# A change to a kernel

A Trainium2 kernel in raw Bass. Each change is traced through the code before it is run; then its result is given, and at the end why.

## The inputs

From the reference program:

~~~python
D_MODEL = 1024
BATCH = 1
SEQ = 256
DEPTH = 2
N_MEM = 256
HEAD_DIM = 64
SWA_HEADS = 8
SWA_KV_HEADS = 2
SWA_GROUP = SWA_HEADS // SWA_KV_HEADS
WINDOW = 128
SB_HEADS = 8
SB_BLOCK = 128
HGRN_HEAD_DIM = 128
HGRN_HEADS = D_MODEL // HGRN_HEAD_DIM
HGRN_CHUNK = 32
XA_HEADS = 4
XA_HEAD_DIM = D_MODEL // XA_HEADS
D_FF = 128 * ((8 * D_MODEL // 3 + 127) // 128)
CONV_WIDTH = 3
ROPE_THETA = 10000.0
EPS = 1e-6
N_EVEN = (DEPTH + 1) // 2
N_ODD = DEPTH // 2
SWA_Q_W = SWA_HEADS * HEAD_DIM
SWA_KV_W = SWA_KV_HEADS * HEAD_DIM
SB_W = SB_HEADS * HEAD_DIM
AB_IN = SWA_Q_W + 2 * SWA_KV_W + 3 * SB_W
AB_OUT = SWA_Q_W + SB_W
N_MIXERS = 2
POOL_WINDOWS = (2, 4, 8, 16)
POOL_GROUPS = len(POOL_WINDOWS)
POOL_GROUP_DIM = D_MODEL // POOL_GROUPS
N_HEADS = 16
N_KV_GROUPS = 4
HEADS_PER_GROUP = N_HEADS // N_KV_GROUPS
HEAD_DIM_2 = D_MODEL // N_HEADS
Q_DIM = N_HEADS * HEAD_DIM_2
KV_DIM = N_KV_GROUPS * HEAD_DIM_2
N_BRANCHES = 3
CMP_STRIDE = 16
CMP_BLOCK = 2 * CMP_STRIDE
def setup_inputs(seed=0):
    out = dict(first_inputs(seed))
    for name, value in second_inputs(seed + 1).items():
        if name != "x":
            out[name + "_2"] = value
    return out
def setup_inputs(seed=0):
    import zlib
    import numpy as np
    out = dict(_drawn_inputs(seed))
    spreads = {}
    factors = {'norm_cross': 8.0,
     'norm_mem': 5.31,
     'swa_q_norm': 5.954,
     'swa_k_norm': 7.579,
     'hgrn_o_norm': 3.441,
     'xa_q_norm': 8.0,
     'xa_k_norm': 7.681,
     'nsa_pe_k_2': 23.017,
     'nsa_pe_v_2': 3.737,
     'swa_sinks': 8.0}
    for name, (base, spread) in spreads.items():
        noise = np.random.default_rng([zlib.crc32(name.encode()), seed]).standard_normal(out[name].shape)
        drawn = base * np.exp(spread * noise) if base else spread * noise
        out[name] = __import__('jax').numpy.asarray(drawn.astype(out[name].dtype))
    for name, factor in factors.items():
        out[name] = (out[name] * factor).astype(out[name].dtype)
    return out
~~~

## The kernel

This version passes the check below. Parts that the changes do not touch are left out, as marked.

~~~python
from contextlib import ExitStack
import concourse.bass as bass
import numpy as np
from concourse import mybir
F32 = mybir.dt.float32
F32R = mybir.dt.float32r
I32 = mybir.dt.int32
U32 = mybir.dt.uint32
ALU = mybir.AluOpType
ACT = mybir.ActivationFunctionType
AX = mybir.AxisListType.X
P = 128
T = 256
D = 1024
NB = D // P
# ... lines 16 to 24 left out
HALF = MOE_FF // 2
# ... lines 26 to 84 left out
def build(nc, stream, x_in, mem_in, pos_in, params, consts, stage_consts, w1_in, out):
    ctx = ExitStack()
    with ctx:
# ... lines 88 to 96 left out
        def over(name, first, cols, dt=F32, skip=0):
            return nc.alloc_sbuf_tensor_at(name, [P, cols], dt, offset=placed[first] + skip * 4)
# ... lines 99 to 104 left out
        hh = sb("hh", NB * BLK, F32R)
# ... lines 106 to 127 left out
        ps = ctx.enter_context(nc.psum_tensor("ps", [P, 8, 512], F32))
# ... lines 129 to 140 left out
        def banks(b, n=2):
            return ps[:, b:b + n, :].rearrange("p b c -> p (b c)")
# ... lines 143 to 263 left out
        few_x_hi = sem("few_x_hi")
# ... lines 265 to 278 left out
        gathered_ps = sem("gathered_ps")
        gathered = sem("gathered")
# ... lines 281 to 310 left out
        CMP_LANE = 66
        CMP_COLS = (20 * BLK, 24 * BLK)
        CMP_V = Wc(8192, P)
        CMP_P = Wc(8704, 1024)
        CMP_PT = Wc(9728, 1024)
        HG_D = [hg_d0[:, :], hg_d1[:, :], hf[:, :]]
        HG_ROUNDS = ["diag", 7, 0, 1, 2, 3, 4, 5, 6]
        HG_OUT = [W((2 * s + 8) if s < 4 else (2 * s - 8 if s < 8 else 2 * s), 2) for s in range(16)]
        SCORE_BANK = (0, 6)
        ident = ident_r[:, :].bitcast(F32)
        halves = lambda t, half: t.rearrange("p (n t) -> p n t", t=2 * half)
        hg_tiles = lambda t: t.rearrange("p (h n t) -> p h n t", h=8, n=2)
        HG_A = W(40, 12).rearrange("p (h n t) -> p h n t", h=8, n=3)
        SB_T = [Wc(4608 + 1024 * i, 1024) for i in range(4)]
        SB_Z = [sb_z[:, 1024 * i:1024 * (i + 1)] for i in range(3)] + [W(14, 4)]
        def place(kind, h):
            return (h % 2) * 2 + h // 2
        def sb_bank(u):
            return 2 + 2 * (u % 2)
        def key_tiles(kind, qt):
            return 1 if kind != "xa" and qt == 0 else 2
        HI_AT = {0: 0, 2: 1, 3: 2, 4: 3, "hg": 4, 6: 5, 7: 6, "pool": 7, "ln0": 8, "ln1": 9}
        POOL_PAD = 16
        def pool_sums(i):
            return Wc(4352 * i, NB * (POOL_PAD + BLK)).rearrange("p (b t) -> p b t", b=NB)
        def xa_bank(pair):
            return 4 + 2 * pair
        def mem_hi(c):
            return alo[:, c * BLK:(c + 1) * BLK]
        def mem_lo(c):
            return alo[:, (8 + c) * BLK:(9 + c) * BLK] if c < 6 else ahi[:, (2 + c) * BLK:(3 + c) * BLK]
        def units(kind):
            if kind == "swa":
                return [(g, qt, 0) for g in range(2) for qt in range(2)]
            if kind == "nsa":
                return [(g, qt, br) for g in range(4) for qt in range(2) for br in range(2)]
            assert False, kind
        def score_scale(kind):
            return 256 ** -0.5 if kind == "xa" else 64 ** -0.5
        def o_bank(kind, o):
            return 4 + o % 2
        def hi_at(g, odd=0):
            return (g + odd * PER_EXPERT) % DEPTH
        def at_least(eng, s, value):
            if not (isinstance(value, int) and value <= 0):
                eng.wait_ge(s, value)
        def source_of(g):
            p = g - PHASES["nsa_in"].g
            if 0 <= p < len(NSA_SLOTS):
                return PHASES["nsa_in"].g + NSA_SLOTS[p]
            for layer in range(2):
                s = g - PHASES[f"kv{layer}"].g
                if 4 <= s < 12:
                    return g + 4 if s < 8 else g - 4
            s = g - PHASES["hg_in"].g
# ... lines 366 to 371 stand in the diff
                    body(pair * 2 + odd, odd)
        def wait_lo(eng, g, e=0):
            eng.wait_ge(lo_ready[g % RAWS], e * (PER_EXPERT // RAWS) + (g // RAWS + 1))
        def few_flag(eng):
            eng.wait_ge(few_ready, 1)
            return eng.value_load(few[0:1, 0:1]) > 0
        @block.sync
        def _(sp):
            sp.dma_start(x[:, :], x_in).then_inc(x_loaded, 16)
            sp.dma_start(const[:, :], consts).then_inc(params_loaded, 16)
            sp.dma_start(par[:, :], params).then_inc(params_loaded, 16)
            sp.dma_start(Wc(10752, 256).bitcast(I32), pos_in).then_inc(positions_loaded, 16)
            for k in range(RAWS):
                sp.dma_start(raw[k][:, :], stream[k]).then_inc(raw_loaded[k], 16)
            def load(g, source):
                sp.wait_ge(slot_used, g + (1 - RAWS))
                sp.dma_start(raw[g % RAWS][:, :], stream[source]).then_inc(raw_loaded[g % RAWS], 16)
            def expert_slot(g):
                part, s = divmod(g - FIRST, HALF + HALF // 2)
                return (g - s % 2, s % 2) if s < HALF else (g, None)
            for g in range(RAWS, FIRST):
                load(g, source_of(g))
            with sp.Fori(0, EXPERTS) as e:
                for g in range(FIRST, FIRST + PER_EXPERT):
                    sp.wait_ge(slot_used, e * PER_EXPERT + (g + 1 - RAWS))
                    at, half = expert_slot(g)
                    to = raw[g % RAWS]
                    if half is None:
                        sp.dma_start(to[:, :], stream[e * PER_EXPERT + at]).then_inc(raw_loaded[g % RAWS], 16)
                    else:
                        two = stream[bass.ds(e * PER_EXPERT + at, 2)].rearrange("two p (b h x) -> p b two h x", b=2, h=2)
                        sp.dma_start(to[:, :].rearrange("p (b two x) -> p b two x", b=2, two=2), two[:, :, :, half]).then_inc(
                            raw_loaded[g % RAWS], 16)
            for g in range(SLOTS, STREAM):
                load(g, g)
            for c in range(QUARTERS):
                sp.wait_ge(x_ready, QUARTERS * 3 + c + 1)
                sp.dma_start(out[:, c * 512:(c + 1) * 512], x[:, c * 512:(c + 1) * 512]).then_inc(out_stored, 16)
            for k in range(RAWS):
                last = max(g for g in range(STREAM) if g % RAWS == k)
                sp.wait_ge(raw_loaded[k], 16 * (last // RAWS + 1))
            sp.wait_ge(out_stored, 16 * QUARTERS)
        @block.gpsimd
        def _(pool):
            def split_lo(g, e=0, odd=0):
                pool.wait_ge(hi_ready, e * PER_EXPERT + (g + 1))
                nc.gpsimd.tensor_tensor(wlo[g % RAWS][:, :], raw[g % RAWS][:, :], whi[hi_at(g, odd)][:, :].bitcast(F32),
                                        ALU.subtract).then_inc(lo_ready[g % RAWS], 1)
            for n, b0 in enumerate((12, 16)):
                pool.wait_ge(nsa_roped, 5 + n)
                for half in range(2):
                    there, here = slice(64 * half, 64 * half + 64), slice(64 - 64 * half, 128 - 64 * half)
                    pool.dma_start(W(28 + 2 * n, 2)[there, :], W(b0, 2)[here, :]).then_inc(keys_swapped, 16)
            with pool.If(few_flag(pool)):
                pass
# ... lines 427 to 432 left out
        def _(act):
# ... lines 434 to 438 left out
            def split_hi(g, e=0, odd=0):
# ... lines 440 to 442 left out
                nc.scalar.activation(whi[hi_at(g, odd)][:, :], raw[g % RAWS][:, :], ACT.Copy).then_inc(hi_ready, 1)
# ... lines 444 to 455 left out
            def round_quarter(c, src):
                nc.scalar.activation(hh[:, c * 512:(c + 1) * 512], src[:, c * 512:(c + 1) * 512], ACT.Copy).then_inc(hi_done, 1)
# ... lines 458 to 481 left out
            def exponentials(kind, u, nk, bank):
                act.wait_ge(negmax_ready, u + 1)
                probs, s0, scores = PROBS[u % 3], STATS[u % 3], banks(bank)
# ... lines 485 to 491 left out
            def softmax_act(kind, u0, between=None):
# ... lines 493 to 497 left out
                for step in range(len(us) + 2):
                    if step < len(us):
                        exponentials(kind, u0 + step, P * key_tiles(kind, us[step][1]), SCORE_BANK[(u0 + step) % 2])
                    if step >= 2:
# ... lines 502 to 505 left out
                        nc.scalar.activation(r3(PT[u % 2], 4)[:, :, 0:nk], r3(banks(2), 4)[:, :, 0:nk], ACT.Copy).then_inc(pt_copied, 1)
# ... lines 507 to 531 left out
            def xa_act(layer, before):
# ... lines 533 to 543 left out
                def head_rstd_of(n, block, bank, banks_read):
                    act.wait_ge(xa_sums, 3 * layer + n)
                    r = W(block, 2 * banks_read)
                    link(nc.scalar.activation(r, banks(bank, banks_read), ACT.Ln, scale=1.0 / 256, bias=C("eps6")))
                    nc.scalar.activation(r, r, ACT.Exp, scale=-0.5).then_inc(xa_rstd, 1)
                def keep_values(j, bank=3):
                    act.wait_ge(v_turned, 2 + 4 * layer + j)
                    nc.scalar.activation(r3(W(24, 8), 2)[:, :, j * 256:(j + 1) * 256], r3(ps[:, bank, :], 2), ACT.Copy).then_inc(v_copied, 1)
                def keep_turned(pair):
                    u = u0 + pair
                    act.wait_ge(pt_ready, u + 1)
                    nc.scalar.activation(PT[u % 2], banks(xa_bank(pair)), ACT.Copy).then_inc(pt_copied, 1)
# ... lines 556 to 590 left out
            def swa_rstd():
                act.wait_ge(head_sums, 1)
                link(nc.scalar.activation(W(23, 5), banks(3, 3)[:, 0:5 * BLK], ACT.Ln, scale=1.0 / 64, bias=C("eps6")))
# ... lines 594 to 640 left out
            for s in range(hg.n):
                if s >= 8:
                    act.wait_ge(slot_used, hg.g + s + 1)
                    act.wait_ge(banks_drained, hg.e + s)
                    nc.scalar.activation(HG_OUT[s], ps[:, (hg.g + s) % BANKS, :], ACT.Copy).then_inc(banks_drained, 1)
# ... lines 646 to 650 left out
                if s == 9:
                    act.wait_ge(hg_s, 3)
                    nc.scalar.activation(HG_A[:, :, 1, :], r3(banks(4), 8), ACT.Copy).then_inc(hg_a, 1)
                if 6 <= s <= 13 and s != 8:
                    decay_factors(s - 4 if s < 8 else s - 5)
                if 10 <= s <= 13:
                    j = s - 10
                    act.wait_ge(hg_turned, j + 1)
                    nc.scalar.activation(r3(hg_values[:, :], 2)[:, :, j * 256:(j + 1) * 256], r3(ps[:, 3, :], 2), ACT.Copy).then_inc(hg_kept, 1)
# ... lines 660 to 694 left out
            for g in range(QUARTERS):
                act.wait_ge(acc_drained, QUARTERS + g + 1)
                nc.scalar.activation(pool_sums(1)[:, 2 * g:2 * g + 2, POOL_PAD:POOL_PAD + 1], xb(2 * g, 2).rearrange("p (b t) -> p b t", b=2)[:, :, 0:1],
                                     ACT.Copy).then_inc(pool_first, 1)
            for g in range(QUARTERS):
                act.wait_ge(pool_mixed, g + 1)
                round_quarter(g, hf)
                nc.scalar.activation(x[:, g * 512:(g + 1) * 512], x[:, g * 512:(g + 1) * 512], ACT.Copy, scale=ALPHA).then_inc(pool_scaled, 1)
# ... lines 703 to 716 left out
                                     bias=small[:, 281:282]).then_inc(cmp_silu, 1)
                load_exp()
            def cmp_exponentials():
                act.wait_ge(cmp_shifted, 1)
                rows = CMP_P.rearrange("p (a c) -> p a c", c=32)[:, :, 0:NCMP]
                nc.scalar.activation(rows, rows, ACT.Exp).then_inc(cmp_exp, 1)
            def cmp_probs_kept():
                act.wait_ge(cmp_turned, 1)
                nc.scalar.activation(CMP_PT, banks(5), ACT.Copy).then_inc(cmp_ready, 1)
            split_phase("nsa_in", {2: branch_gates, 4: cmp_hidden_silu, 7: cmp_exponentials, 8: cmp_probs_kept})
            act.wait_ge(v_turned, 10)
            nc.scalar.activation(W(24, 2), ps[:, 4, :], ACT.Copy)
            act.wait_ge(v_turned, 11)
            nc.scalar.activation(W(26, 2), ps[:, 3, :], ACT.Copy).then_inc(v_copied, 1)
            softmax_act("nsa", NSA_U)
            split_phase("nsa_out")
            layer_norm_act(2)
            act.wait_ge(top2_diff, 1)
            nc.scalar.activation(small[:, 504:506], small[:, 504:506], ACT.Exp).then_inc(top2_exp, 1)
            act.wait_ge(x_turned, 1)
            nc.scalar.activation(FEW_TOK_HI, banks(3, 4), ACT.Copy).then_inc(x_tokens, 1)
            def few_keep_hi(e, q):
                act.wait_ge(few_turned, e * HALF + (q + 1))
                nc.scalar.activation(few_act(ahi, q), ps[:, 7, 0:2 * P], ACT.Copy).then_inc(few_act_hi, 1)
            def few_keep_y(e):
                act.wait_ge(slot_used, e * PER_EXPERT + (FIRST + PER_EXPERT))
                at_least(act, spread_out, e * 2)
                nc.scalar.activation(FEW_Y_HI, banks(3), ACT.Identity, scale=slot_weight(e)).then_inc(y_hi, 1)
            def few_keep_give(half):
                act.wait_ge(spread_ps, half + 1)
                nc.scalar.activation(few_r[:, FEW_GIVE + 1024 * half:FEW_GIVE + 1024 * (half + 1)], banks(5), ACT.Copy).then_inc(spread_ready, 1)
            def few_expert(e):
                for part in range(2):
                    gu, down = PHASES[f"moe_gu{part}"], PHASES[f"moe_down{part}"]
                    for s in range(gu.n):
                        q = part * (HALF // 2) + s // 2
                        if part == 0 and s == 2 and e:
                            act.wait_ge(slot_weights, 1)
                            few_keep_y(e - 1)
                        if s % 2:
                            act.wait_ge(slot_used, e * PER_EXPERT + (gu.g + s + 1))
                            act.wait_ge(few_tok, e * HALF + (q + 1))
                            nc.scalar.activation(few_gate(q), ps[:, q % 2, 0:2 * P], ACT.Silu).then_inc(gate_act, 1)
                        if s % 2 and q % (HALF // 2):
                            few_keep_hi(e, q - 1)
                        if used_later(gu.g + s + DEPTH, e):
                            split_hi(gu.g + s + DEPTH, e, e % 2)
                        if part == 0 and e == 0 and s in (2, 6):
                            few_keep_give(s // 6)
                            if s == 2:
                                act.wait_ge(slot_weights_ps, 1)
                                nc.scalar.activation(small[:, 480:488], ps[:, 2, 0:EXPERTS], ACT.Copy).then_inc(slot_weights, 1)
                    for s in range(down.n):
                        if s == 1:
                            few_keep_hi(e, q)
# ... lines 772 to 777 stand in the diff
                at_least(act, spread_out, (EXPERTS - 1) * 2)
                nc.scalar.activation(FEW_Y_HI[:, 0:512], ps[:, 3, :], ACT.Identity, scale=slot_weight(EXPERTS - 1)).then_inc(y_hi, 1)
                act.wait_ge(slot_used, EXPERTS * PER_EXPERT + FIRST)
                nc.scalar.activation(FEW_Y_HI[:, 512:1024], ps[:, 4, :], ACT.Identity, scale=slot_weight(EXPERTS - 1)).then_inc(y_hi, 1)
            with act.Else():
                def expert(e, odd):
                    for part in range(2):
                        gu, down = PHASES[f"moe_gu{part}"], PHASES[f"moe_down{part}"]
                        for s in range(gu.n):
                            bank = pair_bank(part * HALF + s)
                            act.wait_ge(slot_used, e * PER_EXPERT + (gu.g + (s | 1) + 1))
                            act.wait_ge(act_ready, e * (2 * HALF) + (gu.a + s - 2))
                            nc.scalar.activation(Wc(512 * ((part * HALF + s) % 4), BLK), ps[:, bank, 0:BLK], ACT.Silu).then_inc(gate_act, 1)
                            split_hi(gu.g + s + DEPTH, e, odd)
                        for s in range(down.n):
                            split_hi(down.g + s + DEPTH, e, odd)
                expert_pairs(act, expert)
            load_log_exp()
            layer_norm_act(3)
        @block.tensor
        def _(pe):
            mm = nc.tensor.matmul
            def split_mm(out_ap, hi_w, lo_w, hi_x, lo_x, start, stop, **kw):
                mm(out_ap, hi_w, hi_x, start=start, stop=False, **kw)
                mm(out_ap, hi_w, lo_x, start=False, stop=False, **kw)
                return mm(out_ap, lo_w, hi_x, start=False, stop=stop, **kw)
            def keep_warm(bank, n):
                for _ in range(n):
                    mm(ps[:, bank, 0:BLK], zero[:, :], zero[:, :].unsqueeze(1).to_broadcast([P, 2, P]), start=True, stop=True)
            def proj_slot(ph, s, e=0, h=None, odd=0, idle=0, norm=None, first=0, src=None):
                g, bank = ph.g + s, (ph.g + s) % BANKS
                hi, lo = whi[hi_at(g, odd)], wlo[g % RAWS]
                wait_lo(pe, g, e)
                if ph.e + s > 2:
                    pe.wait_ge(banks_drained, e * (2 * HALF) + (ph.e + s - 2))
                if norm is not None:
                    keep_warm(bank, 6)
                    pe.wait_ge(rstd_ready, norm + 1)
                keep_warm(bank, idle)
                waits = h is not None and s == first
                by_rows = [(b, c) for b in range(2) for c in range(NB)]
                for b, c in sorted(by_rows, key=lambda bc: bc[1]) if waits else by_rows:
                    if waits and b == 0 and c % 2 == 0:
                        pe.wait_ge(h_ready, QUARTERS * (h - 1) + c // 2 + 1)
                    w = slice((b * NB + c) * P, (b * NB + c + 1) * P)
                    x_hi, x_lo = (t[:, c * BLK:(c + 1) * BLK] for t in (hh, hl)) if src is None else src(c)
                    last = split_mm(ps[:, bank, b * BLK:(b + 1) * BLK], hi[:, w], lo[:, w], x_hi, x_lo,
                                    c == 0 and not (waits and b), c == NB - 1, skip_group_check=waits)
                last.then_inc(slot_used, 1)
            def proj_pe(name, h, then=None, idle=0, norm=None):
                ph = PHASES[name]
                for s in range(ph.n):
                    proj_slot(ph, s, h=h, idle=0 if s else idle, norm=None if s else norm)
                    if then is not None and s in then:
                        then[s]()
# ... lines 833 to 870 left out
            def layer_norm_pe(i, wait, idle):
                sums_pe(x, MEAN_BANK[i], wait).then_inc(mean_ready, 1)
                keep_warm(7, idle)
                norm_pe(8 + i)
            def ffn_pe(layer, h, norm, idle):
                at_least(pe, acc_drained, QUARTERS * layer)
                for i in range(4):
                    ph = PHASES[f"ffn{layer}_{i}"]
                    if ph.kind == "gu":
                        for s in range(ph.n):
                            first = i == 0 and s == 0
                            proj_slot(ph, s, h=h if i == 0 else None, idle=idle if first else 0, norm=norm if first else None)
# ... lines 883 to 951 left out
            def xa_pe(layer, h):
# ... lines 953 to 995 left out
                for s in range(12):
                    if 4 <= s < 8:
                        proj_slot(kv, s, h=h + 1, first=4)
# ... lines 999 to 1069 left out
            keep_warm(7, 8)
# ... lines 1071 to 1081 left out
            for u in range(4):
                keep_warm(7, 8 if u == 0 else 4)
# ... lines 1084 to 1127 left out
            keep_warm(0, 10)
# ... lines 1129 to 1152 left out
            keep_warm(4, 4)
# ... lines 1154 to 1157 left out
            keep_warm(7, 24)
# ... lines 1159 to 1162 left out
            for g in range(4):
                keep_warm(7, 0 if g else 20)
                pe.wait_ge(h_ready, QUARTERS * 12 + g + 1)
                for b in range(2):
                    for c in range(2):
                        w = slice(((g * 2 + b) * 2 + c) * P, ((g * 2 + b) * 2 + c + 1) * P)
                        m = slice((2 * g + c) * BLK, (2 * g + c + 1) * BLK)
                        last = split_mm(ps[:, g, b * BLK:(b + 1) * BLK], hi[:, w], lo[:, w], hh[:, m], hl[:, m],
# ... lines 1171 to 1264 left out
            keep_warm(7, 24)
# ... lines 1266 to 1269 left out
            keep_warm(7, 4)
# ... lines 1271 to 1278 left out
            keep_warm(7, 14)
# ... lines 1280 to 1286 left out
            keep_warm(7, 14)
            def few_gather(pair, r, bank):
# ... lines 1289 to 1296 left out
                last.then_inc(gathered_ps, 1)
# ... lines 1298 to 1312 left out
            def few_gu(gu, s, e, q):
# ... lines 1314 to 1318 left out
                for c in range(NB // 2):
                    n = e % 2 * NB + s % 2 * 4 + c
                    at = slice(n * P, (n + 1) * P)
                    last = split_x(ps[:, bank, :].rearrange("p (m n) -> p m n", m=4), hh[:, at], hl[:, at], by_in(whi[hi_at(g, e % 2)], c),
# ... lines 1323 to 1348 left out
                    rows = slice(c * P, (c + 1) * P)
                    for b in range(2):
                        w = slice(c * 1024 + b * 512, c * 1024 + (b + 1) * 512)
                        last = split_x(ps[:, 3 + b, :], few_act(ahi, q)[:, rows], few_act(alo, q)[:, rows], hi[:, w], lo[:, w],
                                       start=opens and c == 0, stop=closes and c == 1, skip_group_check=True)
                last.then_inc(slot_used, 1)
            def few_spread(e, r, bank):
                give = few_r[:, FEW_GIVE + e * 256:FEW_GIVE + (e + 1) * 256]
                for c in range(4):
                    n = 4 * r + c
                    to = ps[:, bank + c // 2, (c % 2) * 256:(c % 2 + 1) * 256]
                    mm(to, FEW_Y_HI[:, n * P:(n + 1) * P], give, start=True, stop=False)
                    last = mm(to, FEW_Y_LO[:, n * P:(n + 1) * P], give, start=False, stop=True)
                last.then_inc(spread_out, 1)
            def few_expert(e):
                pe.wait_ge(gathered, e + 1)
                for part in range(2):
                    gu, down = PHASES[f"moe_gu{part}"], PHASES[f"moe_down{part}"]
                    for s in range(gu.n):
                        q = part * (HALF // 2) + s // 2
                        few_gu(gu, s, e, q)
                        if s % 2 == 1 and q % (HALF // 2):
                            few_turn(e, q - 1)
                        if part == 0 and e == 0 and s in (2, 6):
                            pe.wait_ge(gather_kept, 2)
                            if s == 6:
                                pe.wait_ge(spread_ready, 1)
                            few_give(s // 6)
                            if s == 2:
                                few_slot_weights()
                    if part == 0 and e:
                        pe.wait_ge(y_kept, e)
                    for s in range(down.n):
                        if e == EXPERTS - 1 and part == 1 and s == down.n - 1:
                            few_down_last(down, s, e, part * (HALF // 2) + s)
                        else:
                            few_down(down, s, e, part * (HALF // 2) + s, part == 0 and s == 0, part == 1 and s == down.n - 1)
                        if s == 1:
                            few_turn(e, q)
                        if part == 0 and e and s in (2, 5):
                            if s == 2:
                                pe.wait_ge(gather_kept, 2 * (e // 2 + 1))
                                pe.wait_ge(spread_ready, 2)
                            else:
                                pe.wait_ge(y_added, e * 2)
                            few_spread(e - 1, s // 4, 5)
                        if part == 1 and e % 2 and e < EXPERTS - 1 and s in (0, 2):
                            if s == 0:
                                pe.wait_ge(y_added, e * 2 + 1)
                            else:
                                pe.wait_ge(gather_kept, e + 2)
                            few_gather((e + 1) // 2, s // 2, 5)
            with pe.If(few_flag(pe)):
                pe.wait_ge(places_built, 1)
                pe.wait_ge(x_tokens, 1)
# ... lines 1404 to 1409 stand in the diff
                few_spread(EXPERTS - 1, 0, 5)
                pe.wait_ge(y_kept, EXPERTS + 1)
                few_spread(EXPERTS - 1, 1, 3)
            with pe.Else():
                pe.wait_ge(x_tokens, 1)
                pe.wait_ge(cw_diag, 1)
                for n in range(4):
                    last = mm(ps[:, n, :], C("ones"), Wc(n * 512, 512), start=True, stop=True)
                last.then_inc(cw_ps, 1)
                pe.wait_ge(h_ready, QUARTERS * 17)
                pe.wait_ge(cw_ready, 1)
                acc_zero(True, False)
                def many_gu(gu, s, e, odd, j):
                    g, k = gu.g + s, s % 2
                    hi, lo = whi[hi_at(g, odd)], wlo[g % RAWS]
                    wait_lo(pe, g, e)
                    if k == 0:
                        pe.wait_ge(banks_drained, e * (2 * HALF) + (gu.e + s - 2))
                        for i in range(2):
                            mm(ps[:, pair_bank(j + i), :], zero[:, :], zero[:, :].unsqueeze(1).to_broadcast([P, 4, P]), start=True, stop=False,
                               skip_group_check=True)
                    for b in range(2):
                        for i in range(2):
                            for c in range(NB // 2):
                                w = slice(((b * 2 + i) * 4 + c) * P, ((b * 2 + i) * 4 + c + 1) * P)
                                m = slice((4 * k + c) * BLK, (4 * k + c + 1) * BLK)
                                last = split_mm(ps[:, pair_bank(j - k + i), b * BLK:(b + 1) * BLK], hi[:, w], lo[:, w], hh[:, m], hl[:, m],
                                                False, k == 1 and c == NB // 2 - 1, skip_group_check=True)
                    last.then_inc(slot_used, 1)
                def expert(e, odd):
                    for part in range(2):
                        gu, down = PHASES[f"moe_gu{part}"], PHASES[f"moe_down{part}"]
                        for s in range(gu.n):
                            many_gu(gu, s, e, odd, part * HALF + s)
                        for s in range(down.n):
                            down_slot(down, s, gu.a, e, odd)
                expert_pairs(pe, expert)
                acc_zero(False, True).then_inc(acc_ready, 1)
            layer_norm_pe(3, lambda c: pe.wait_ge(acc_drained, QUARTERS * 3 + c + 1), 12)
        @block.vector
        def _(dve):
            chain, order = [0], [dve_step]
            V = nc.vector
            def step(ins):
                chain[0] = chain[0] + 1
                ins.then_inc(order[0], 1)
            def sync():
                dve.wait_ge(order[0], chain[0])
            def link(ins):
                step(ins)
                sync()
            def split_lo(g, e=0, odd=0):
                dve.wait_ge(hi_ready, e * PER_EXPERT + (g + 1))
                V.tensor_tensor(wlo[g % RAWS][:, :], raw[g % RAWS][:, :], whi[hi_at(g, odd)][:, :].bitcast(F32),
                                ALU.subtract).then_inc(lo_ready[g % RAWS], 1)
# ... lines 1465 to 1506 left out
            def to_hi(src):
                return lambda c: step(V.tensor_copy(q4(hh, c), q4(src, c)))
            def to_lo(src):
                return lambda c: V.tensor_tensor(q4(hl, c), q4(src, c), q4(hh, c).bitcast(F32), ALU.subtract).then_inc(h_ready, 1)
# ... lines 1511 to 1544 left out
            def maxima(kind, u, g, nk, bank):
                s0 = STATS[u % 3]
                dve.wait_ge(scores_ready, u + 1)
                link(V.tensor_reduce(small[:, s0:s0 + 4], r3(banks(bank), 4)[:, :, 0:nk], AX, ALU.max))
# ... lines 1549 to 1587 left out
            def evacuate(o, blocks, col, bank, width=P):
                b0, n = blocks
                view = lambda t: t[:, :].rearrange("p (b c) -> p b c", b=NB)[:, b0:b0 + n, col:col + width]
                src = banks(bank)[:, 0:n * width].rearrange("p (b c) -> p b c", b=n)
                link(V.tensor_copy(view(hh), src))
                V.tensor_tensor(view(hl), src, view(hh).bitcast(F32), ALU.subtract).then_inc(o_drained, 1)
            def conv_ffn(layer, l, alpha):
                conv = l is not None
                for i in range(4):
# ... lines 1597 to 1601 left out
                    first = 0 if i == 0 else HALF
                    for s in range(ph.n):
# ... lines 1604 to 1607 left out
                        if conv:
                            for b in range(2):
                                p0 = b * FF + first + s
# ... lines 1611 to 1613 left out
                            for tap in (1, 2):
                                for b in range(2):
                                    p0 = b * FF + first + s
# ... lines 1617 to 1751 left out
            def swa_rope():
# ... lines 1753 to 1756 left out
                rope(W(0, 5), banks(3, 3)[:, 0:5 * BLK], 5, W(34), W(33), W(28, 5)).then_inc(heads_ready, 1)
# ... lines 1758 to 1764 left out
            V.tensor_copy(W(38, 4), banks(5)).then_inc(v_copied, 1)
            dve.wait_ge(stage_loaded, 16)
            def sb_masked(u):
                dve.wait_ge(z_ready, u + 1)
                V.tensor_tensor(r3(SB_Z[u], 2), r3(banks(sb_bank(u)), 2), stage[:, 512:1024].unsqueeze(1).to_broadcast([P, 2, 512]),
# ... lines 1770 to 1773 left out
            for st in range(9):
# ... lines 1775 to 1778 left out
                if 1 <= st < 5:
                    u = st - 1
                    dve.wait_ge(cs_ready, u + 1)
                    V.tensor_tensor(SB_Z[u], SB_Z[u], banks(2 * (u % 2)), ALU.subtract).then_inc(d_ready, 1)
# ... lines 1783 to 1842 left out
            def keep(k):
# ... lines 1844 to 1850 left out
                for tt in range(2):
                    ins = V.copy_predicated(HG_A[:, :, 2 * tt, :], mask.unsqueeze(1).to_broadcast([P, 8, P]),
                                            hg_tiles(banks(4, 4))[:, :, tt, :])
# ... lines 1854 to 1957 left out
            def cmp_columns():
                dve.wait_ge(cmp_dup, 1)
                for br in range(2):
                    lanes = Wc(CMP_COLS[br], 8 * CMP_LANE).rearrange("p (j c) -> p c j", c=CMP_LANE)
                    for odd in range(2):
                        rows = slice(64 * odd, 64 * odd + 64)
                        ins = V.tensor_copy(lanes[rows, 0:64, :], banks(3 + 2 * br)[rows, :].rearrange("p (n j two) -> p n j two", j=8, two=2)[:, :, :, odd])
# ... lines 1965 to 2017 left out
                    cmp_columns()
                if p == 3:
                    nsa_rope(0)
                    cmp_hidden_bias()
                if p == 4:
                    nsa_rope(1)
                if p == 5:
                    nsa_rope(2)
                    cmp_kept()
                if p == 6:
                    nsa_rope(3)
                    cmp_rope()
                if p == 7:
                    nsa_rope(4)
                    cmp_softmax()
                if p == 8:
                    nsa_rope(5)
            softmax_dve("nsa", NSA_U, NSA_O, lambda g: (2 * g, 2))
            attention_whole(NSA_O + 8)
            proj_add("nsa_out", ALPHA)
            split_lo(FIRST + AHEAD)
            layer_norm(2, 16, last=True)
            dve.wait_ge(logits_t, NB)
            V.tensor_copy(W(50)[0:8, :], ps[0:8, 0, 0:BLK]).then_inc(logits_kept, 1)
            dve.wait_ge(logits_ps, 1)
            link(V.tensor_copy(small[:, 448:464], ps[:, 1, 0:16]))
            for tt in range(2):
                step(V.max(small[:, 464 + 8 * tt:472 + 8 * tt], small[:, 448 + 8 * tt:456 + 8 * tt]))
            sync()
            for tt in range(2):
                step(V.max_index(idx[:, 8 * tt:8 * tt + 8], small[:, 464 + 8 * tt:472 + 8 * tt], small[:, 448 + 8 * tt:456 + 8 * tt]))
            sync()
            step(V.tensor_copy(small[:, 480:496], idx[:, :]))
            V.tensor_tensor(small[:, 504:506], small[:, 465:474:8], small[:, 464:473:8], ALU.subtract).then_inc(top2_diff, 1)
            sync()
            dve.wait_ge(top2_exp, 1)
            link(V.tensor_scalar(small[:, 506:508], small[:, 504:506], 1.0, None, ALU.add))
            link(V.reciprocal(small[:, 506:508], small[:, 506:508]))
            link(V.tensor_tensor(small[:, 508:510], small[:, 504:506], small[:, 506:508], ALU.mult))
            for tt in range(2):
                link(V.tensor_scalar(small[:, 576 + 8 * tt:584 + 8 * tt], C("iota8"), small[:, 480 + 8 * tt:481 + 8 * tt],
                                     small[:, 506 + tt:507 + tt], ALU.is_equal, ALU.mult))
                link(V.tensor_scalar(small[:, 592 + 8 * tt:600 + 8 * tt], C("iota8"), small[:, 481 + 8 * tt:482 + 8 * tt],
                                     small[:, 508 + tt:509 + tt], ALU.is_equal, ALU.mult))
            link(V.tensor_tensor(small[:, 576:592], small[:, 576:592], small[:, 592:608], ALU.add))
            V.tensor_scalar(small[:, 608:624], small[:, 576:592], 0.0, None, ALU.is_gt).then_inc(picked, 1)
            dve.wait_ge(x_tokens, 1)
            V.tensor_tensor(FEW_TOK_LO, banks(3, 4), FEW_TOK_HI.bitcast(F32), ALU.subtract).then_inc(x_tokens_lo, 1)
            dve.wait_ge(counts_ps, 1)
            step(V.tensor_reduce(small[:, 472:473], ps[:, 1, 16:24], AX, ALU.max))
            dve.wait_ge(picked, 1)
            step(V.tensor_tensor(small[:, 448:464], ps[:, 1, 0:16], small[:, 608:624], ALU.mult))
            sync()
            V.tensor_scalar(few[:, :], small[:, 472:473], float(P), None, ALU.is_le).then_inc(few_ready, 1)
            with dve.If(few_flag(dve)):
# ... lines 2073 to 2083 stand in the diff
                    return halves_kept[0]
                def keep_x_lo(r, odd, bank, kept):
                    dve.wait_ge(few_x_hi, kept)
                    return V.tensor_tensor(x_part(hl, r, odd), gathered_part(bank, odd), x_part(hh, r, odd).bitcast(F32), ALU.subtract)
                def keep_gathered(pair, r):
                    dve.wait_ge(gathered_ps, 2 * pair + r + 1)
                    kept = [keep_x_hi(r, odd, 5) for odd in range(2)]
                    for odd in range(2):
                        lo = keep_x_lo(r, odd, 5, kept[odd])
                        if r:
                            lo.then_inc(gathered, 1)
                    V.memset(small[:, 639:640], 0.0).then_inc(gather_kept, 1)
                V.memset(small[:, 638:639], 0.0).then_inc(few_tok, 2)
                for n in range(4):
                    ins = take_of(n)
                ins.then_inc(places_built, 1)
# ... lines 2100 to 2113 stand in the diff
                ins.then_inc(places_built, 1)
                V.tensor_scalar(x[:, :], x[:, :], ALPHA, None, ALU.mult).then_inc(y_added, 1)
                def few_keep_y_lo(e):
                    dve.wait_ge(y_hi, e + 1)
                    V.scalar_tensor_tensor(out=FEW_Y_LO, in0=banks(3), scalar=slot_weight(e), in1=FEW_Y_HI.bitcast(F32), op0=ALU.mult,
                                           op1=ALU.subtract).then_inc(y_kept, 1)
                def few_keep_lo(e, q):
                    dve.wait_ge(few_act_hi, e * HALF + (q + 1))
                    V.tensor_tensor(few_act(alo, q), ps[:, 7, 0:2 * P], few_act(ahi, q).bitcast(F32), ALU.subtract).then_inc(act_ready, 1)
                def add_y(e, r):
                    half = slice(1024 * r, 1024 * (r + 1))
                    dve.wait_ge(spread_out, e * 2 + (r + 1))
                    dve.wait_ge(y_added, e * 2 + (r + 1))
                    V.tensor_tensor(x[:, half], x[:, half], banks(5), ALU.add).then_inc(y_added, 1)
                def few_expert(e):
                    for part in range(2):
                        gu, down = PHASES[f"moe_gu{part}"], PHASES[f"moe_down{part}"]
                        for s in range(gu.n):
                            q = part * (HALF // 2) + s // 2
                            if s % 2:
                                dve.wait_ge(gate_act, e * HALF + (PHASES["moe_gu0"].a + q + 1))
                                V.tensor_tensor(few_tok_act(q), few_gate(q), ps[:, q % 2, 2 * P:4 * P], ALU.mult).then_inc(few_tok, 1)
                            if s % 2 and q % (HALF // 2):
                                few_keep_lo(e, q - 1)
                            if used_later(gu.g + s + DEPTH, e):
                                split_lo(gu.g + s + DEPTH, e, e % 2)
                            if part == 0 and s == 3 and e:
                                few_keep_y_lo(e - 1)
                        for s in range(down.n):
                            if s == 1:
                                few_keep_lo(e, q)
                            if part == 1 and e % 2 and e < EXPERTS - 1 and s in (1, 3):
                                keep_gathered((e + 1) // 2, s // 2)
                            if used_later(down.g + s + DEPTH, e):
                                split_lo(down.g + s + DEPTH, e, e % 2)
                            if part == 0 and e and s in (3, 6):
                                add_y(e - 1, s // 6)
                for e in range(EXPERTS):
                    few_expert(e)
                for b in range(2):
                    at = slice(512 * b, 512 * (b + 1))
                    dve.wait_ge(y_hi, EXPERTS + b)
                    V.scalar_tensor_tensor(out=FEW_Y_LO[:, at], in0=ps[:, 3 + b, :], scalar=slot_weight(EXPERTS - 1),
                                           in1=FEW_Y_HI[:, at].bitcast(F32), op0=ALU.mult, op1=ALU.subtract).then_inc(y_kept, 1)
                dve.wait_ge(y_added, 2 * EXPERTS - 1)
                for c in range(QUARTERS):
                    dve.wait_ge(spread_out, 2 * EXPERTS - 1 + c // 2)
                    V.tensor_tensor(xs(c), xs(c), ps[:, (5, 6, 3, 4)[c], :], ALU.add).then_inc(acc_drained, 1)
            with dve.Else():
                split_h(x)
                dve.wait_ge(x_tokens, 1)
                for tt in range(2):
                    ins = V.tensor_tensor(r3(Wc(tt * 1024, 1024), 8), ident.unsqueeze(1).to_broadcast([P, 8, P]),
                                          small[:, 576 + 8 * tt:584 + 8 * tt].unsqueeze(2).to_broadcast([P, 8, P]), ALU.mult)
                    if tt == 0:
# ... lines 2169 to 2172 left out
                for tt in range(2):
                    ins = V.tensor_copy(r3(cw, 8)[:, :, tt * P:(tt + 1) * P], r3(banks(2 * tt), 8))
# ... lines 2175 to 2222 left out
def _constants():
# ... lines 2224 to 2227 left out
    first = (i % 64) < 32
    rot[i[first] + 32, i[first]] = -1.0
    rot[i[~first] - 32, i[~first]] = 1.0
# ... lines 2231 to 2305 left out
~~~

## The check

Each version is built for the chip and then run in the instruction-level simulator with its race detector on. The run must end, and the outputs must be finite and agree with the reference within bounds. A version can fail by a data race, a semaphore race, a deadlock, NaN or inf, wrong values, a read of memory that it has not written, or a refusal by the build. The simulator fills memory that was never written with NaN and refuses most reads of bytes that still belong to an earlier tile. The race detector takes semaphore waits and drains, with what follows from them, as order. Queue order serves between TensorE's matmuls and transposes, except in the row-tile case below; on another engine it does not order a compute instruction's write after an earlier compute instruction's read, whatever the distance. It also counts as data races, when nothing orders them, two engines on one PSUM bank and 32-partition quadrant, reads included; two matmuls from different row tiles of one tiling mode into one bank and quadrant; and two Pool instructions in which different Q7 cores both read or both write the same 16 partitions, the cores being counted from each operand's start partition. A wait on an engine's compute instruction covers its earlier compute instructions. Most reads of SBUF or PSUM bytes last written under another tensor's name are refused, padding included.

## Change 1, to the kernel above

~~~diff
--- before.py
+++ after.py
@@ -366,6 +366,10 @@
             return g + 4 if 0 <= s < 4 else (g - 4 if 4 <= s < 8 else g)
         def used_later(g, e):
             return e < EXPERTS - 1 or g < FIRST + PER_EXPERT
+        def x_part(t, r, odd):
+            return t[:, odd * 1024 + r * 512:odd * 1024 + (r + 1) * 512].rearrange("p (c n) -> p c n", c=4)
+        def gathered_part(bank, odd):
+            return banks(bank).rearrange("p (c e n) -> p c e n", c=4, e=2)[:, :, odd]
         def expert_pairs(eng, body):
             with eng.Fori(0, EXPERTS // 2) as pair:
                 for odd in range(2):
@@ -772,6 +776,11 @@
                         if used_later(down.g + s + DEPTH, e):
                             split_hi(down.g + s + DEPTH, e, e % 2)
             with act.If(few_flag(act)):
+                for odd in range(2):
+                    for r in range(2):
+                        if odd == 0:
+                            act.wait_ge(gathered_ps, r + 1)
+                        nc.scalar.activation(x_part(hh, r, odd), gathered_part(5 - 2 * r, odd), ACT.Copy).then_inc(few_x_hi, 1)
                 for e in range(EXPERTS):
                     few_expert(e)
                 act.wait_ge(y_first_bank, 1)
@@ -1404,6 +1413,7 @@
                 pe.wait_ge(x_tokens_lo, 1)
                 few_gather(0, 0, 5)
                 few_gather(0, 1, 3)
+                keep_warm(7, 14)
                 for e in range(EXPERTS):
                     few_expert(e)
                 pe.wait_ge(y_kept, EXPERTS)
@@ -2073,11 +2083,7 @@
                 def take_of(n):
                     place_at = 448 + (n % 2) * 8 + n // 2
                     return V.tensor_scalar(few_take(n // 2, n % 2), C("places"), small[:, place_at:place_at + 1], None, ALU.is_equal)
-                halves_kept = [0]
-                def x_part(t, r, odd):
-                    return t[:, odd * 1024 + r * 512:odd * 1024 + (r + 1) * 512].rearrange("p (c n) -> p c n", c=4)
-                def gathered_part(bank, odd):
-                    return banks(bank).rearrange("p (c e n) -> p c e n", c=4, e=2)[:, :, odd]
+                halves_kept = [4]
                 def keep_x_hi(r, odd, bank):
                     halves_kept[0] += 1
                     V.tensor_copy(x_part(hh, r, odd), gathered_part(bank, odd)).then_inc(few_x_hi, 1)
@@ -2100,14 +2106,8 @@
                 for n in range(4, 12):
                     take_of(n)
                 for odd in range(2):
-                    if odd == 0:
-                        dve.wait_ge(gathered_ps, 1)
-                    first = keep_x_hi(0, odd, 5)
-                    if odd == 0:
-                        dve.wait_ge(gathered_ps, 2)
-                    second = keep_x_hi(1, odd, 3)
-                    keep_x_lo(0, odd, 5, first)
-                    keep_x_lo(1, odd, 3, second).then_inc(gathered, 1)
+                    keep_x_lo(0, odd, 5, 2 * odd + 1)
+                    keep_x_lo(1, odd, 3, 2 * odd + 2).then_inc(gathered, 1)
                 V.memset(small[:, 639:640], 0.0).then_inc(gather_kept, 2)
                 for n in range(12, 16):
                     ins = take_of(n)
~~~

### Trace

1. The hunks in order.
- Hunk 1 moves `x_part` and `gathered_part` to the shared scope, with unchanged bodies.
- Hunk 2 adds four ScalarE copies at the head of `act.If(few_flag(act))`. They read PSUM `banks(5)` (banks 5, 6) or `banks(3)` (banks 3, 4), write `hh`, wait on `gathered_ps` and increment `few_x_hi`.
- Hunk 3 adds `keep_warm(7, 14)` on TensorE after the two first gathers, which writes `ps[:, 7, 0:BLK]`.
- Hunk 4 starts `halves_kept` at 4 and removes the local helpers.
- Hunk 5 removes the VectorE `keep_x_hi` copies and both `gathered_ps` waits of the first gather. The `keep_x_lo` calls now wait for `few_x_hi` at 1, 2, 3, 4.

2. The ScalarE loop by hand. Call the copies A1 to A4.
- A1 (odd 0, r 0): waits `gathered_ps >= 1`, reads banks 5 and 6 at `e=0`, writes `hh[:, 0:512]`, `few_x_hi` becomes 1.
- A2 (odd 0, r 1): waits `gathered_ps >= 2`, reads banks 3 and 4 at `e=0`, writes `hh[:, 512:1024]`, count 2.
- A3 (odd 1, r 0): no wait, reads banks 5 and 6 at `e=1`, writes `hh[:, 1024:1536]`, count 3.
- A4 (odd 1, r 1): no wait, reads banks 3 and 4 at `e=1`, writes `hh[:, 1536:2048]`, count 4.

`5 - 2 * r` gives 5 and 3, matching `few_gather(0, 0, 5)` and `few_gather(0, 1, 3)`. A3 and A4 follow both waits in the same stream, so each read comes after its gather.

3. Legality. `banks(bank)` is 1024 columns; `c=4, e=2` leaves n = 128, so the source is [128, 4, 128]. `x_part` is 512 columns as [128, 4, 128]. The shapes agree. ScalarE may read PSUM and write SBUF, and `round_quarter` shows an `ACT.Copy` into the F32R tensor `hh` being built. Each `c` spans 256 columns, so c = 0, 1 lie in the first bank and c = 2, 3 in the second: every `gathered_part` touches both banks on all 128 partitions, whichever `odd`.

4. The VectorE loop by hand. `keep_x_lo` is `dve.wait_ge(few_x_hi, kept)` followed by a `tensor_tensor` reading `gathered_part(bank, odd)` and `x_part(hh, r, odd)`.
- D1 (r 0, odd 0): waits 1, reads banks 5, 6 and `hh[:, 0:512]`.
- D2 (r 1, odd 0): waits 2, reads banks 3, 4 and `hh[:, 512:1024]`, then `gathered` becomes 1.
- D3 (r 0, odd 1): waits 3, reads banks 5, 6.
- D4 (r 1, odd 1): waits 4, reads banks 3, 4, then `gathered` becomes 2.

Does each read of `hh` follow its writer? D1 to D4 wait for exactly A1 to A4, so yes. Do the dropped `gathered_ps` waits leave a hole? A1 follows `gathered_ps >= 1` and A2 follows `>= 2`, and the order carries through `few_x_hi` to D1 and D2.

5. Are two engines now on one bank together? Before the change VectorE alone read these banks in this stretch. Now ScalarE reads them as well.
- D1 reads banks 5, 6 after `few_x_hi >= 1`. A3 reads banks 5, 6. D1 waits only for A1, so A3 is not ordered before D1. A3 waits on nothing that VectorE increments after D1: its preceding waits are `few_ready` and `gathered_ps` 1 and 2. TensorE makes those two increments after `places_built >= 1`, `x_tokens` and `x_tokens_lo`, all incremented before D1 in the VectorE stream. So D1 is not ordered before A3 either.
- D2 reads banks 3, 4 after `few_x_hi >= 2`. A4 reads banks 3, 4 with no wait. Here too no order exists in either direction.

The columns differ (`e=0` against `e=1`), but that does not help. The Trainium skill, "PSUM — Partial Sum Buffer", states that a ScalarE read with a VectorE read on one bank and quadrant collides even on disjoint columns, and that guarding must go by bank and quadrant, not by address. The check counts two engines on one bank and quadrant as a data race, reads included. All four quadrants are shared. The pair D1 with A3 is unordered whenever this branch runs.

6. Does the branch run? `few` is `is_le` of the largest count against 128. With 256 tokens, two picks each and 8 logits per token tile, the mean count is 64 per expert. The router values are not printed, so the flag cannot be computed, but a maximum of at most 128 is the likely case. If the flag were false, none of the changed instructions would execute.

7. `keep_warm(7, 14)`. It writes bank 7 after `pe.wait_ge(x_tokens, 1)` and `pe.wait_ge(x_tokens_lo, 1)`. The token copies read `banks(3, 4)`, banks 3 to 6, so bank 7 is not among them. The next printed readers of bank 7 are `few_keep_hi` and `few_keep_lo`, behind `few_turned` and `few_act_hi`, which come from later TensorE work, and matmuls complete in program order. `start=True` clears written-bits in bank 7 only, and no printed group is open there. Some earlier readers of bank 7 lie in lines left out; nothing printed conflicts.

8. Counts on `few_x_hi`. ScalarE supplies 1 to 4. `halves_kept = [4]` makes the first `keep_gathered(1, 0)` return 5 and 6. Could a VectorE increment meet a wait meant for ScalarE? The first VectorE increment comes after `dve.wait_ge(few_x_hi, 4)` in D4, so all four ScalarE increments precede it. Every wait value has one meaning.

9. Deadlock. ScalarE now blocks on `gathered_ps` at the head of the branch. The printed waits before the gathers are `places_built`, `x_tokens` and `x_tokens_lo`. `x_tokens` is incremented by ScalarE before the branch, and the other two by VectorE before D1. The body of `few_gather` is left out. After the gathers `pe.wait_ge(gathered, 1)` needs D2, which needs A2, which needs only the gathers. No cycle shows.

10. Reuse of the banks and of `hh`. `few_give` waits `gather_kept >= 2`, incremented after D4, which covers A1 to A4 through the wait for 4. The ScalarE writes to `hh` follow `gathered_ps`, a TensorE increment that covers earlier matmul reads of `hh`. Earlier VectorE accesses to `hh` precede `x_tokens_lo`, on which the gathers wait. Both directions are closed.

11. Weighing. The build should accept the new copies, the values and semaphore counts are consistent, and no cycle appears. The one fault is in step 5: D1 and A3 on banks 5, 6, then D2 and A4 on banks 3, 4, with no semaphore between them. It holds on every schedule as long as the few-token branch is taken, which step 6 finds likely. The forecast is a data race reported as a PSUM bank conflict between ScalarE and VectorE reads, met first on banks 5 and 6.

Verdict before the run: it fails with a data race (chance of passing: 7 in 100).

### Result

The version failed with a data race.

~~~text
PsumBankConflict: PSUM bank conflict (core 0): Activation READ(ps) and the earlier DVE READ(ps) both use PSUM bank 5, partitions 0-31, and nothing orders them: the earlier instruction is DVE instruction #1413 and engine Activation is only synchronized with DVE instructions through #1404.
Prior Instruction I-28162 : DVE TensorTensor wait:S[few_x_hi]>=1 out=[dt.float32r@hl_67_set:[[2048, 128], [1, 512]]] in=[dt.float32@ps_set+2560:[[4096, 128], [256, 4], [1, 128]], dt.float32@hh_66_set:[[2048, 128], [1, 512]]] op=AluOpType.subtract 
Current Instruction I-2525 : ACT Activation out=[dt.float32r@hh_66_set+1024:[[2048, 128], [1, 512]]] in=[dt.float32@ps_set+2688:[[4096, 128], [256, 4], [1, 128]], 0, 1, 0] func=ActivationFunctionType.Copy  update:S[few_x_hi]++1
~~~

## Trying a fix

Step 5 found it: DVE #1413, waiting `few_x_hi` >= 1, is D1 at offset 2560; the Activation at 2688 is A3, both on bank 5. #1404 is `take_of(3)`, eight takes earlier. D1 must wait for A3; D2, likewise, for A4.

~~~diff
--- before.py
+++ after.py
@@ -2107,6 +2107,6 @@
                     take_of(n)
                 for odd in range(2):
-                    keep_x_lo(0, odd, 5, 2 * odd + 1)
-                    keep_x_lo(1, odd, 3, 2 * odd + 2).then_inc(gathered, 1)
+                    keep_x_lo(0, odd, 5, 3)
+                    keep_x_lo(1, odd, 3, 4).then_inc(gathered, 1)
                 V.memset(small[:, 639:640], 0.0).then_inc(gather_kept, 2)
                 for n in range(12, 16):
~~~

At count 3 both ScalarE reads of banks 5 and 6 are over, and at 4 those of banks 3 and 4, so neither pair shares a bank unordered; A4 beside D1 uses other banks. No count changes, and ScalarE needs nothing from these subtracts, so no cycle forms. What remains is a fault hidden behind the first, such as an unprinted reader of bank 7 meeting `keep_warm(7, 14)`; this looks unlikely. Chance of passing: 90 in 100.

The patched version passed the check.

The run confirms that counts 3 and 4 supply the missing order; the patched version was not run on a chip. The patch cures the fault and keeps the ScalarE copies. It gives up D1's overlap with A2 and A3, and D2's with A3 and A4. With `r` as the outer ScalarE loop, D1 could wait for 2; this was not run. Two sentences before the run need mending. Eight takes lie between `take_of(3)` and D1, so #1404 stands nine instructions before #1413. It is the four ScalarE copies that need nothing from the subtracts: ScalarE's later work in `few_expert` does depend on them, through `gathered` and TensorE, but it comes after the copies, so still no cycle forms.

## Why change 1 failed

The check counts two engines on one PSUM bank and quadrant, with nothing to order them, as a race, reads included. The Trainium skill, "PSUM — Partial Sum Buffer", agrees: such a pair, when it runs at the same time, collides even on disjoint columns and mostly returns wrong data, so on a chip overlapping reads would put the data at risk. Before the change VectorE alone read these banks in this stretch, so no other engine's read could meet it.

The trace in hindsight. Step 5 decided it, and its conclusion holds. One detail in it is false: it places the increment of `x_tokens` in the VectorE stream, but ScalarE makes it, before the branch, as step 9 says. That increment therefore gives no order between D1 and A3 either. Step 6 rested on a guess about the router counts; the message settles it, since both named instructions belong to the few-token branch. Steps 7 and 9 rested on left-out lines. The failing run showed that the first gather completed, and the patched version passed with `keep_warm(7, 14)` and the ScalarE waits in place, which bears both steps out for this check. The pair D2 with A4 was not reported by the failing run; no run had the first pair ordered and the second left open.

To carry over. When a PSUM evacuation is split between ScalarE and VectorE, list the banks and quadrants that each access touches, reads included, and check that waits or drains, with what follows from them, order every cross-engine pair on a shared bank and quadrant in one direction or the other. A wait for the producer of the SBUF operand does not cover the other engine's later reads of different columns in that bank.
